# A change to a kernel

A Trainium2 kernel in Tile for eight cores. Each change is traced through the code before it is run; then its result is given, and at the end why.

## The reference

~~~python
import jax, jax.numpy as jnp
from jax import lax
import numpy as np
D_MODEL = 2048
BATCH = 1
SEQ = 512
DEPTH = 1
FOX_HEAD_DIM = 128
FOX_WIDTH = D_MODEL // 2
FOX_HEADS = FOX_WIDTH // FOX_HEAD_DIM
RWKV_HEAD_DIM = 64
RWKV_WIDTH = D_MODEL // 2
RWKV_HEADS = RWKV_WIDTH // RWKV_HEAD_DIM
DECAY_LORA = max(32, int(round(D_MODEL ** 0.5 * 1.8 / 32)) * 32)
AAA_LORA = max(32, int(round(D_MODEL ** 0.5 * 1.8 / 32)) * 32)
Q_BLOCK = 128
RMS_EPS = 1e-6
GN_EPS = 64e-5
L2_EPS = 1e-12
FOX_SIZES = (FOX_WIDTH, FOX_WIDTH, FOX_WIDTH, FOX_WIDTH, FOX_HEADS)
RWKV_SIZES = (RWKV_WIDTH, RWKV_WIDTH, RWKV_WIDTH, RWKV_WIDTH, DECAY_LORA, AAA_LORA)
FOX_COLS = sum(FOX_SIZES)
RWKV_COLS = sum(RWKV_SIZES)
IN_COLS = FOX_COLS + RWKV_COLS + 2 * D_MODEL
kernel_name = "fox_rwkv7_gated_parallel_hybrid"
def _split(u, sizes):
    idx = [int(i) for i in np.cumsum(sizes)[:-1]]
    return jnp.split(u, idx, axis=-1)
def _rmsnorm(x, g):
    xf = x.astype(jnp.float32)
    y = xf * lax.rsqrt(jnp.mean(xf * xf, axis=-1, keepdims=True) + RMS_EPS)
    return (y * g.astype(jnp.float32)).astype(x.dtype)
def _token_shift(u, mu):
    prev = jnp.pad(u, ((0, 0), (1, 0), (0, 0)))[:, :-1]
    return u + (prev - u) * mu
def _fox_attention(q, k, v, log_f):
    c = jnp.cumsum(log_f, axis=-1)
    T = q.shape[2]
    scale = FOX_HEAD_DIM ** -0.5
    outs = []
    for i in range(T // Q_BLOCK):
        s0, e = i * Q_BLOCK, (i + 1) * Q_BLOCK
        qb, kb, vb = q[:, :, s0:e], k[:, :, :e], v[:, :, :e]
        logits = (jnp.einsum('bhqd,bhkd->bhqk', qb, kb) * scale
                  + c[:, :, s0:e, None] - c[:, :, None, :e])
        causal = jnp.arange(e)[None, :] <= jnp.arange(s0, e)[:, None]
        logits = jnp.where(causal, logits, -jnp.inf)
        p = jax.nn.softmax(logits, axis=-1)
        outs.append(jnp.einsum('bhqk,bhkd->bhqd', p, vb))
    return jnp.concatenate(outs, axis=2)
def _rwkv7_scan(r, decay, k, v, kk, b):
    B, T, H, N = r.shape
    S0 = jnp.zeros((B, H, N, N), jnp.float32)
    xs = tuple(jnp.moveaxis(t, 1, 0) for t in (r, decay, k, v, kk, b))
    def step(S, inp):
        r_t, w_t, k_t, v_t, kk_t, b_t = inp
        sa = jnp.einsum('bhvk,bhk->bhv', S, -kk_t)
        S = (S * w_t[:, :, None, :] + sa[..., None] * b_t[:, :, None, :]
             + v_t[..., None] * k_t[:, :, None, :])
        y = jnp.einsum('bhvk,bhk->bhv', S, r_t)
        return S, y
    _, ys = lax.scan(step, S0, xs)
    return jnp.moveaxis(ys, 0, 1)
def _hybrid_layer(x, norm_gain, w_in, fox_forget_bias, rwkv_shift_mix, rwkv_w0, rwkv_w2,
                  rwkv_a0, rwkv_a2, rwkv_k_k, rwkv_k_a, rwkv_r_k, rwkv_ln_w, rwkv_ln_b,
                  w_proj_fox, w_proj_rwkv, w_out):
    B, T, _ = x.shape
    f32 = jnp.float32
    h = _rmsnorm(x, norm_gain)
    u = h @ w_in
    u_fox, u_rwkv, g_a, g_b = _split(u, (FOX_COLS, RWKV_COLS, D_MODEL, D_MODEL))
    q, k, v, z_a, f_logit = _split(u_fox.astype(f32), FOX_SIZES)
    to_heads = lambda t: t.reshape(B, T, FOX_HEADS, FOX_HEAD_DIM).transpose(0, 2, 1, 3)
    log_f = jax.nn.log_sigmoid(f_logit + fox_forget_bias.astype(f32)).transpose(0, 2, 1)
    o_a = _fox_attention(to_heads(q), to_heads(k), to_heads(v), log_f)
    o_a = o_a.transpose(0, 2, 1, 3).reshape(B, T, FOX_WIDTH) * jax.nn.silu(z_a)
    u_rwkv = _token_shift(u_rwkv.astype(f32), rwkv_shift_mix.astype(f32))
    r, kr, vr, z_b, w_down, a_down = _split(u_rwkv, RWKV_SIZES)
    w = -jax.nn.softplus(-(rwkv_w0.astype(f32) + jnp.tanh(w_down) @ rwkv_w2.astype(f32))) - 0.5
    decay = jnp.exp(-jnp.exp(w))
    a = jax.nn.sigmoid(rwkv_a0.astype(f32) + a_down @ rwkv_a2.astype(f32))
    heads = lambda t: t.reshape(B, T, RWKV_HEADS, RWKV_HEAD_DIM)
    kk = heads(kr * rwkv_k_k.astype(f32))
    kk = kk / jnp.maximum(jnp.sqrt(jnp.sum(kk * kk, axis=-1, keepdims=True)), L2_EPS)
    kr = kr * (1.0 + (a - 1.0) * rwkv_k_a.astype(f32))
    rh, kh, vh, ah = heads(r), heads(kr), heads(vr), heads(a)
    y = _rwkv7_scan(rh, heads(decay), kh, vh, kk, kk * ah)
    mu = jnp.mean(y, axis=-1, keepdims=True)
    var = jnp.mean(jnp.square(y - mu), axis=-1, keepdims=True)
    y = ((y - mu) * lax.rsqrt(var + GN_EPS)).reshape(B, T, RWKV_WIDTH)
    y = y * rwkv_ln_w.astype(f32) + rwkv_ln_b.astype(f32)
    bonus = jnp.sum(rh * kh * rwkv_r_k.astype(f32), axis=-1, keepdims=True) * vh
    o_b = (y + bonus.reshape(B, T, RWKV_WIDTH)) * jax.nn.silu(z_b)
    o_a = o_a.astype(x.dtype) @ w_proj_fox
    o_b = o_b.astype(x.dtype) @ w_proj_rwkv
    m = jax.nn.sigmoid(g_a) * o_a + jax.nn.sigmoid(g_b) * o_b
    return x + m @ w_out
def setup_float32(seed: int = 0) -> dict:
    key = jax.random.key(0)
    ks = jax.random.split(key, 20)
    n = jax.random.normal
    L, D = DEPTH, D_MODEL
    return {
        "x": n(ks[0], (BATCH, SEQ, D), jnp.float32),
        "norm_gain": 1.0 + 0.05 * n(ks[1], (L, D), jnp.float32),
        "w_in": n(ks[2], (L, D, IN_COLS), jnp.float32) * D ** -0.5,
        "fox_forget_bias": 3.0 + 0.5 * n(ks[3], (L, FOX_HEADS), jnp.float32),
        "rwkv_shift_mix": jax.random.uniform(ks[4], (L, RWKV_COLS), jnp.float32),
        "rwkv_w0": jax.random.uniform(ks[5], (L, RWKV_WIDTH), jnp.float32, -6.5, -1.5),
        "rwkv_w2": n(ks[6], (L, DECAY_LORA, RWKV_WIDTH), jnp.float32) * 0.5 * DECAY_LORA ** -0.5,
        "rwkv_a0": 0.1 * n(ks[7], (L, RWKV_WIDTH), jnp.float32),
        "rwkv_a2": n(ks[8], (L, AAA_LORA, RWKV_WIDTH), jnp.float32) * AAA_LORA ** -0.5,
        "rwkv_k_k": 0.85 + 0.05 * n(ks[9], (L, RWKV_WIDTH), jnp.float32),
        "rwkv_k_a": 1.0 + 0.05 * n(ks[10], (L, RWKV_WIDTH), jnp.float32),
        "rwkv_r_k": -0.04 + 0.02 * n(ks[11], (L, RWKV_HEADS, RWKV_HEAD_DIM), jnp.float32),
        "rwkv_ln_w": 1.0 + 0.05 * n(ks[12], (L, RWKV_WIDTH), jnp.float32),
        "rwkv_ln_b": 0.02 * n(ks[13], (L, RWKV_WIDTH), jnp.float32),
        "w_proj_fox": n(ks[14], (L, FOX_WIDTH, D), jnp.float32) * FOX_WIDTH ** -0.5,
        "w_proj_rwkv": n(ks[15], (L, RWKV_WIDTH, D), jnp.float32) * RWKV_WIDTH ** -0.5,
        "w_out": n(ks[16], (L, D, D), jnp.float32) * D ** -0.5,
        "final_norm_gain": 1.0 + 0.05 * n(ks[17], (D,), jnp.float32),
    }
def reference_float32(x, norm_gain, w_in, fox_forget_bias, rwkv_shift_mix, rwkv_w0, rwkv_w2,
              rwkv_a0, rwkv_a2, rwkv_k_k, rwkv_k_a, rwkv_r_k, rwkv_ln_w, rwkv_ln_b,
              w_proj_fox, w_proj_rwkv, w_out, final_norm_gain):
    h = x
    for l in range(DEPTH):
        h = _hybrid_layer(h, norm_gain[l], w_in[l], fox_forget_bias[l], rwkv_shift_mix[l],
                          rwkv_w0[l], rwkv_w2[l], rwkv_a0[l], rwkv_a2[l], rwkv_k_k[l],
                          rwkv_k_a[l], rwkv_r_k[l], rwkv_ln_w[l], rwkv_ln_b[l],
                          w_proj_fox[l], w_proj_rwkv[l], w_out[l])
    return _rmsnorm(h, final_norm_gain)
_drawn_inputs = setup_float32
def setup_float32(seed=0):
    import zlib
    import numpy as np
    out = dict(_drawn_inputs(seed))
    spreads = {}
    factors = {'rwkv_w2': 8.0,
     'rwkv_a0': 6.271,
     'rwkv_k_k': 4.531,
     'rwkv_k_a': 4.337,
     'rwkv_r_k': 4.888,
     'rwkv_ln_w': 4.73,
     'rwkv_ln_b': 8.0}
    for name, (base, spread) in spreads.items():
        noise = np.random.default_rng([zlib.crc32(name.encode()), seed]).standard_normal(out[name].shape)
        drawn = base * np.exp(spread * noise) if base else spread * noise
        out[name] = __import__('jax').numpy.asarray(drawn.astype(out[name].dtype))
    for name, factor in factors.items():
        out[name] = (out[name] * factor).astype(out[name].dtype)
    return out
def setup_inputs():
    return {k: jnp.asarray(v).astype(jnp.bfloat16) for k, v in setup_float32(0).items()}
def reference(**inputs):
    out = reference_float32(**{k: v.astype(jnp.float32) for k, v in inputs.items()})
    return jax.tree.map(lambda v: v.astype(jnp.bfloat16), out)
~~~

## The kernel

This version passes the check below. Parts that the changes do not touch are left out, as marked.

~~~python
import math
from concourse import mybir
import concourse.bass as bass
BF = mybir.dt.bfloat16
F32 = mybir.dt.float32
ACT = mybir.ActivationFunctionType
ALU = mybir.AluOpType
AX = mybir.AxisListType
C8 = ("core_a", "core_b", "hbm")
GROUPS = [list(range(8))]
P = 128
T = 512
D = 2048
FOXW = 1024
RB = 4104
GA = 4104 + 4288
GB = GA + 2048
CDEC = math.exp(-0.5)
SHARE = {'cbn': 'ls', 'qT': 'Em', 'kT': 'rnh', 'fth': 'kk', 'fzs': 'shk', 'yT': 'kkr', 'dW': 'kkr', 'ysq': 'sq', 'yz': 'b', 'y2': 'av', 'thz': 'thw', 'rk': 'fa', 'bv': 'tha', 'zw': 'shwd', 'bz': 'shad', 'm0': 'sq', 'm1': 'b', 'm2': 'av', 'm3': 'kkr', 'nPQ': 'sg', 'yo0': 'w_ga', 'yo1': 'w_gb', 'KX': 'xn', 'xs': 'xh', 'RhT': 'LT0', 'S': 'LT1', 'w_o': 'w_kr', 'w_pfr': 'w_vz'}
def input_shard_spec():
    v = (None, C8)
    return {
        "fox_forget_bias": v,
        "rwkv_w0": v, "rwkv_a0": v, "rwkv_k_k": v, "rwkv_k_a": v,
        "rwkv_ln_w": v, "rwkv_ln_b": v,
        "rwkv_r_k": (None, C8, None),
        "rwkv_w2": (None, None, C8), "rwkv_a2": (None, None, C8),
        "w_proj_fox": (None, None, C8), "w_proj_rwkv": (None, None, C8),
        "w_out": (None, None, C8),
        "final_norm_gain": (C8,),
    }
def kernel(tc, ins, outs):
    nc = tc.nc
    V = nc.vector
# ... lines 35 to 38 left out
    with tc.sbuf_pool(name="const", bufs=1) as cp, tc.sbuf_pool(name="act", bufs=1) as ap, tc.sbuf_pool(name="tmp", bufs=2) as tp, \
            tc.psum_pool(name="pu", bufs=2) as pu, tc.psum_pool(name="pw", bufs=4) as pw, \
            tc.psum_pool(name="ph", bufs=1) as ph:
        def at(shape, dt, name):
            return ap.tile(list(shape), dt, name=name, tag=SHARE.get(name, name))
        def psu(shape=(P, 512), dt=F32):
            return pu.tile(list(shape), dt, name="u", tag="u")
        def psw(shape=(P, 512), dt=F32):
            return pw.tile(list(shape), dt, name="w", tag="w")
        dep = mybir.DependencyInfo(mybir.DependencyClass.Sync, mybir.DependencyReason.DATA)
        prg = cp.tile([16, P], BF, name="prg")
        nc.sync.dma_start(out=prg[:], in_=ins["norm_gain"][0].rearrange("(k p) -> k p", p=P))
        xh = at([P, 1024], BF, "xh")
        for hf in range(2):
            nc.sync.dma_start(out=xh[64 * hf:64 * hf + 64, :], in_=x[bass.ds(spid * 64, 64), 1024 * hf:1024 * hf + 1024])
        hT = at([P, 4, 4, 8, 64], BF, "hT")
        lor = at([96, 2, T], BF, "lor")
        oa_all = at([P, 8, T], BF, "oa_all")
        ob_all = [at([P, 8, 256], BF, f"ob_all{j}") for j in range(2)]
        w_fvf = at([P, 16, 154], BF, "w_fvf")
        w_fq = at([P, 16, P], BF, "w_fq")
        w_fk = at([P, 16, P], BF, "w_fk")
        w_fz = at([P, 16, P], BF, "w_fz")
        mall = [w[:].rearrange("p a b -> p (a b)")[:, 0:2048].rearrange("p (r f) -> p r f", r=8) for w in (w_fq, w_fk, w_fz, w_fvf)]
        rcvs = [at([P, 8, 260], BF, f"rcv{t}")[:] for t in range(4)]
        shared = [hT[:], lor[:], oa_all[:], ob_all[0][:], ob_all[1][:]] + mall + rcvs
        cm = tc.collective(replica_groups=GROUPS, shared_outs=shared, sems=16)
        cc = cm.__enter__()
        nsem = [0]
        def send(dst, src, pat="R p f -> S p R f"):
            i = nsem[0]
            nsem[0] += 1
            inc = cc.remote_dma_broadcast_einops(dst, src, remote_sem=cc.sems[i], repeat=pat)
            cc.wait_inc(cc.sems[i], inc, acquire=[dst])
        chain = []
        def queued(inst, lag=2):
            if len(chain) >= lag:
                tc.add_manual_dep(inst.ins, chain[-lag].ins.name, dep, reason="bounded load queue")
            chain.append(inst)
        def wcols(t, col, n, dyn=None, pieces=1, free=False):
            for j in range(pieces):
                kk = 16 // pieces
                rows = win[j * kk * P:(j + 1) * kk * P]
                src = rows[:, bass.ds(spid * (n if dyn is None else dyn) + col, n)]
                with nc.allow_non_contiguous_dma(reason="narrow column slices"):
                    d_ = nc.sync.dma_start(out=t[:, j * kk:(j + 1) * kk, :], in_=src.rearrange("(k p) c -> p k c", p=P))
                    if not free:
                        queued(d_)
        wkr = at([P, 2, 16, P], BF, "w_kr")
        wvz = at([P, 2, 16, P], BF, "w_vz")
        w_k, w_r, w_v, w_zb = wkr[:, 0], wkr[:, 1], wvz[:, 0], wvz[:, 1]
        w_ga = at([P, 16, 256], BF, "w_ga")
        w_gb = at([P, 16, 256], BF, "w_gb")
        wcols(w_fvf[:, :, 0:P], 2048, P, free=True)
        wcols(w_fvf[:, :, 129:141], RB + 4096, 12, free=True)
        wcols(w_fvf[:, :, 141:153], RB + 4192, 12, free=True)
        wcols(w_fvf[:, :, P:P + 1], 4096, 1, free=True)
        prm = cp.tile([16, P], BF, name="prm")
        V.memset(prm[:], 0.0)
        mu = ins["rwkv_shift_mix"]
        w2 = at([96, P], BF, "w2")
        a2 = at([96, P], BF, "a2")
        fb = cp.tile([P, 1], BF, name="fb")
        fgb = cp.tile([P, 256], BF, name="fgb")
# ... lines 103 to 113 left out
        ident = cp.tile([P, P], BF, name="ident")
# ... lines 115 to 117 left out
        mhalf = cp.tile([P, 8], F32, name="mhalf")
        V.memset(mhalf[:], -0.5)
        warm = tp.tile([P, 8], F32, name="warm")
        nc.scalar.activation(warm[:], mhalf[:], ACT.Square)
        pairm = cp.tile([P, P], F32, name="pairm")
        V.memset(pairm[:], 0.0)
        for i0 in range(2):
            for j0 in range(2):
                nc.vector.tensor_copy(pairm[64 * i0:64 * i0 + 64, 64 * j0:64 * j0 + 64], ident[64 * i0:64 * i0 + 64, 64 * i0:64 * i0 + 64])
        def sel(t, pattern, op, base, cm, fill=0.0):
            nc.gpsimd.affine_select(out=t, in_=t, pattern=pattern, compare_op=op, fill=fill, base=base,
                                    channel_multiplier=cm)
        pgs = psw((P, 16), BF)
        nc.tensor.transpose(pgs[:], prg[:], ident[0:16, 0:16])
        gc = cp.tile([P, 16], F32, name="gc")
        nc.vector.tensor_copy(gc[:], pgs[:])
        xn = at([P, 1024], BF, "xn")
        ss = tp.tile([P, 1], F32, name="ss")
        nc.scalar.activation(xn[:], xh[:], ACT.Square, accum_out=ss[:])
        pss0 = psw((P, 1))
        nc.tensor.matmul(pss0[:], lhsT=pairm[:], rhs=ss[:], start=True, stop=True)
        ms = tp.tile([P, 1], F32, name="ms")
        nc.vector.tensor_scalar(out=ms[:], in0=pss0[:], scalar1=1.0 / D, scalar2=1e-6, op0=ALU.mult, op1=ALU.add)
        rs = tp.tile([P, 1], F32, name="rs")
        nc.gpsimd.tensor_tensor(out=rs[:], in0=ms[:], in1=mhalf[:, 0:1], op=ALU.pow)
        nc.vector.tensor_scalar(out=xn[:], in0=xh[:], scalar1=rs[:], scalar2=None, op0=ALU.mult)
        hs = at([P, 4, 2, 2, 64], BF, "hs")
        for g in range(4):
            pt = psw((P, 2, P), BF)
            for j in range(2):
                nc.tensor.transpose(pt[:, j, :], xn[:, (2 * g + j) * P:(2 * g + j + 1) * P], ident[:])
# ... lines 149 to 152 left out
            else:
                for j in range(2):
                    kb = 2 * g + j
                    for hf in range(2):
                        nc.scalar.activation(hs[:, g, j, hf], pt[:, j, 64 * hf:64 * hf + 64], ACT.Copy,
                                             scale=gc[:, kb + 8 * hf:kb + 8 * hf + 1])
            send(hT[:, g], hs[:, g].rearrange("p a b t -> p (a b) t"), "R p k t -> S p k R t")
        KORD = [(g, j, hf) for g in range(4) for j in range(2) for hf in range(2)]
        def kidx(q):
            return 2 * q[0] + q[1] + 8 * q[2]
        def hrhs(q):
            return hT[:, q[0], 2 * q[1] + q[2]].rearrange("p r t -> p (r t)")
        def ones(shape, name, v=1.0, dt=BF):
            t = cp.tile(list(shape), dt, name=name)
            V.memset(t[:], v)
            return t
# ... lines 169 to 171 left out
        LEV = [2, 4, 8, 16, 32]
# ... lines 173 to 179 left out
        m_ui = cp.tile([P, P], BF, name="m_ui")
        V.tensor_copy(m_ui[:], bd[:])
        sel(m_ui[:], [[1, P]], ALU.is_ge, 0, -1)
        m_su = cp.tile([P, P], BF, name="m_su")
# ... lines 184 to 195 left out
        bd64 = cp.tile([P, P], BF, name="bd64")
        V.tensor_scalar(out=bd64[:], in0=bd[:], scalar1=1.0 / 64, scalar2=None, op0=ALU.mult)
        cmat = cp.tile([P, P], BF, name="cmat")
        V.tensor_sub(cmat[:], ident[:], bd64[:])
        m_nsu = cp.tile([P, P], BF, name="m_nsu")
        V.tensor_scalar(out=m_nsu[:], in0=m_su[:], scalar1=-1.0, scalar2=None, op0=ALU.mult)
        rst = ones([P, 8, 64], "rst", 1.0)
        V.memset(rst[:, :, 0:1], 0.0)
        i2 = cp.tile([P, 64], BF, name="i2")
# ... lines 205 to 208 left out
        for s in LEV:
            nb = 64 // s
            idh = ident[:].rearrange("p (n two s) -> p n two s", two=2, s=s)
            mxd[s] = cp.tile([P, nb, s], BF, name=f"mxd{s}")
            V.tensor_tensor(out=mxd[s][:], in0=mx[s][:].unsqueeze(2).to_broadcast([P, nb, s]), in1=idh[:, :, 0, :], op=ALU.max)
            for h in range(2):
                t = cp.tile([P, 512], BF, name=f"xz{s}_{h}")
# ... lines 216 to 218 left out
        m2ti = cp.tile([P, P], BF, name="m2ti")
        V.tensor_add(m2ti[:], m2t[:].rearrange("p a b -> p (a b)"), ident[:])
        gtbd = ones([P, 8, P], "gtbd", 0.0)
        E = at([P, 8, 65], BF, "E")
        V.memset(E[:, :, 0:1], 1.0)
        eps6 = ones([P, 1], "eps6", 1e-6, F32)
        nc.scalar.copy(wkr[0:1, 0, 0, 0:1], hs[0:1, 3, 0, 1, 0:1])
        wcols(w_k, RB + 1024, P, pieces=2)
        wcols(w_r, RB, P, pieces=2)
        wcols(w_v, RB + 2048, P, pieces=2)
        wcols(w_zb, RB + 3072, P, pieces=2)
        wcols(w_fq, 0, P, pieces=2)
        wcols(w_fk, 1024, P, pieces=2)
        wcols(w_fz, 3072, P, pieces=2)
        wcols(w_ga, GA, 256, pieces=2)
        wcols(w_gb, GB, 256, pieces=2)
        w_pfr = at([P, 2, 8, 256], BF, "w_pfr")
        w_pf, w_pr = w_pfr[:, 0], w_pfr[:, 1]
        queued(nc.sync.dma_start(out=w_pf, in_=ins["w_proj_fox"][0].rearrange("(k p) c -> p k c", p=P)))
        queued(nc.sync.dma_start(out=w_pr, in_=ins["w_proj_rwkv"][0].rearrange("(k p) c -> p k c", p=P)))
        w_o = at([P, 16, 256], BF, "w_o")
        queued(nc.sync.dma_start(out=w_o[:], in_=ins["w_out"][0].rearrange("(k p) c -> p k c", p=P)))
        ld_(out=fgb[:], in_=ins["final_norm_gain"][:].partition_broadcast(P))
        xs = at([P, 4, 256], BF, "xs")
        queued(nc.sync.dma_start(out=xs[:], in_=x[:, bass.ds(spid * 256, 256)].rearrange("(t p) c -> p t c", p=P)))
        def proj(w, m=P, c0=0, mid=None, at_=9):
            ps = psu()
            for i, q in enumerate(KORD):
                if i == at_ and mid is not None:
                    mid()
                nc.tensor.matmul(ps[0:m, :], lhsT=w[:, kidx(q), c0:c0 + m], rhs=hrhs(q), start=(i == 0), stop=(i == 15))
            return ps
        def shifted(ps, j, name, m=P, dt=BF):
            t1 = tp.tile([P, 520], BF, name="t1", bufs=3)
            V.memset(t1[:, 0:1], 0.0)
            nc.scalar.activation(t1[0:m, 1:513], ps[0:m, :], ACT.Identity, scale=pc[0:m, 23 + j:24 + j])
            o = at([P, T], dt, "sh" + name)
            nc.vector.scalar_tensor_tensor(out=o[0:m, :], in0=ps[0:m, :], scalar=omu[0:m, j:j + 1],
                                           in1=t1[0:m, 0:512], op0=ALU.mult, op1=ALU.add)
            return o
        def bt(name, dt=BF, shape=(P, T)):
            return at(shape, dt, name)
# ... lines 261 to 284 left out
        pc = cp.tile([P, 32], F32, name="pc")
        nc.vector.tensor_copy(pc[:, 16:32], pps[:])
        w0h = cp.tile([P, 2], F32, name="w0h")
        nc.vector.tensor_scalar(out=w0h[:], in0=pc[:, 16:18], scalar1=0.5, scalar2=None, op0=ALU.mult)
        kah = cp.tile([P, 2], F32, name="kah")
        nc.vector.tensor_scalar(out=kah[:, 0:1], in0=pc[:, 19:20], scalar1=0.5, scalar2=None, op0=ALU.mult)
        nc.vector.tensor_scalar(out=kah[:, 1:2], in0=pc[:, 19:20], scalar1=-0.5, scalar2=1.0, op0=ALU.mult, op1=ALU.add)
        omu = cp.tile([P, 6], F32, name="omu")
        nc.vector.tensor_scalar(out=omu[:], in0=pc[:, 23:29], scalar1=-1.0, scalar2=1.0, op0=ALU.mult, op1=ALU.add)
        rkbd = cp.tile([P, P], BF, name="rkbd")
# ... lines 295 to 303 left out
        V.scalar_tensor_tensor(out=lf[:], in0=fl[:], scalar=0.0, in1=fln[:], op0=ALU.min, op1=ALU.subtract)
        lfs = [bt(f"lfs{j}", BF, shape=(P, 4)) for j in range(3)]
        rem = bt("rem", F32, shape=(P, 4))
        V.tensor_scalar(out=rem[:], in0=lf[:], scalar1=-1.0, scalar2=None, op0=ALU.mult)
# ... lines 308 to 314 left out
        V.tensor_scalar(out=kkr[:], in0=ks[:], scalar1=pc[:, 18:19], scalar2=None, op0=ALU.mult)
# ... lines 316 to 322 left out
        V.tensor_scalar(out=ssm[:], in0=pss[:], scalar1=1e-24, scalar2=None, op0=ALU.max)
# ... lines 324 to 339 left out
        V.tensor_scalar(out=ld, in0=sg[:], scalar1=-CDEC / 2, scalar2=-CDEC / 2, op0=ALU.mult, op1=ALU.add)
# ... lines 341 to 347 left out
        for bk in range(4):
            for j in range(3):
                nc.tensor.matmul(pc_b[:, bk, :], lhsT=lfs[j][:, bk:bk + 1].to_broadcast([P, P]), rhs=ut[:, 0, :],
                                 start=(j == 0), stop=(j == 2))
        pof = psw((P, 4))
        for j in range(3):
            nc.tensor.matmul(pof[:], lhsT=ut[:, 1, :], rhs=lfs[j][:], start=(j == 0), stop=(j == 2))
        off = bt("off", F32, shape=(P, 4))
        V.tensor_tensor_scan(off[:], ut[:, 1, 0:4], pof[:], 0.0, ALU.mult, ALU.add)
        cbn = bt("cbn", F32, shape=(P, 4, P))
        nc.scalar.activation(cbn[:, 0, :], pc_b[:, 0, :], ACT.Copy)
        for bk in range(1, 4):
            nc.scalar.activation(cbn[:, bk, :], pc_b[:, bk, :], ACT.Identity, bias=off[:, bk - 1:bk])
        rnh = bt("rnh", BF, shape=(P, 4, 2, 64))
        V.tensor_copy(rnh[:], rnf[:].unsqueeze(3).to_broadcast([P, 4, 2, 64]))
        rn = psw((P, 4, P))
        def rn_mm():
            for p in range(4):
                nc.tensor.matmul(rn[:, p, :], lhsT=rnh[:, p].rearrange("p h k -> p (h k)"), rhs=ident[:], start=True, stop=True)
# ... lines 367 to 370 left out
        av = bt("av")
        V.tensor_scalar(out=av[:], in0=tha[:], scalar1=0.5, scalar2=0.5, op0=ALU.mult, op1=ALU.add)
        fa = bt("fa")
        V.tensor_scalar(out=fa[:], in0=tha[:], scalar1=kah[:, 0:1], scalar2=kah[:, 1:2], op0=ALU.mult, op1=ALU.add)
        kp = bt("kp")
        nc.gpsimd.tensor_mul(kp[:], ks[:], fa[:])
        b = bt("b")
        V.tensor_mul(b[:], kk[:], av[:])
        def c8(t):
            return t[:].rearrange("p (a b) -> p a b", b=64)
        WC = E[:, :, 64:65].to_broadcast([P, 8, 64])
        kt = bt("kt")
        V.tensor_tensor(out=c8(kt), in0=c8(kk), in1=E[:, :, 0:64], op=ALU.mult)
# ... lines 384 to 392 left out
        V.tensor_tensor(out=c8(rt), in0=c8(rr), in1=E[:, :, 1:65], op=ALU.mult)
        def gram(l, r, h, alloc=psw):
            ps = alloc((P, 4, P))
            for p in range(4):
                nc.tensor.matmul(ps[:, p, :], lhsT=l[64 * h:64 * h + 64, p * P:(p + 1) * P],
                                 rhs=r[64 * h:64 * h + 64, p * P:(p + 1) * P], start=True, stop=True)
            return ps
        def mb(m):
            return m.unsqueeze(1).to_broadcast([P, 4, P])
        idb = mb(ident[:])
        LT, Dm, DT = [], [], []
        GB1 = at([P, 4, 4, P], BF, "GB1")
        GB2 = at([P, 4, 4, P], BF, "GB2")
        pg = {}
        def first_grams():
            for h in range(2):
                pg[h, 0] = gram(btl, kt, h)
                pg[h, 1] = gram(kt, btl, h)
        ps_fq = proj(w_fq, mid=first_grams, at_=11)
        msched.__exit__(None, None, None)
        qT = bt("qT")
        nc.scalar.activation(qT[:], ps_fq[:], ACT.Copy, scale=P ** -0.5)
        for h in range(2):
            ps = pg[h, 0]
            lt = bt(f"LT{h}", shape=(P, 4, P))
            V.tensor_tensor(out=lt[:], in0=ps[:], in1=mb(m_nsu[:]), op=ALU.mult)
            V.tensor_tensor(out=lt[:], in0=lt[:], in1=idb, op=ALU.add)
            LT.append(lt)
            dt_ = GB2[:, 2 + h]
            V.tensor_tensor(out=dt_, in0=lt[:], in1=mb(m2ti[:]), op=ALU.mult)
            ps = pg[h, 1]
            d = GB2[:, h]
            V.tensor_tensor(out=d, in0=ps[:], in1=mb(m2[:].rearrange("p a b -> p (a b)")), op=ALU.mult)
            V.tensor_tensor(out=d, in0=d, in1=idb, op=ALU.add)
            Dm.append(d)
            DT.append(dt_)
        KX = bt("KX", shape=(P, 4, 2, P))
        Vt = bt("Vt", shape=(P, 4, P))
# ... lines 431 to 434 left out
        def pss_(shape=(P, 512), dt=F32):
            sidx[0] += 1
            return ph.tile(list(shape), dt, name="side", tag=f"hg{sidx[0] % 2}")
        def ttr(src):
            ps = pss_((P, 4, P), BF)
            for p in range(4):
                nc.tensor.transpose(ps[:, p, :], src[:, p * P:(p + 1) * P], ident[:])
            return ps
        def side_t(src, dst, eng):
            ps = ttr(src)
            if dst is KX:
                nc.scalar.activation(KX[:, :, :, 0:64], ps[:].rearrange("q a (h k) -> q a h k", h=2), ACT.Copy)
            elif eng == "v":
                V.tensor_copy(dst[:], ps[:])
            else:
                nc.scalar.activation(dst[:], ps[:], ACT.Copy)
        def side_g(dct, l, r, m, t, h):
            ps = gram(l, r, h, pss_)
            nc.scalar.activation(t, ps[:], ACT.Copy)
            nc.gpsimd.tensor_tensor(out=t, in0=t, in1=mb(m[:]), op=ALU.mult)
            dct[h] = t
        def side_kv():
            ps = pss_((P, 4, 2, 64))
            for p in range(4):
                for h in range(2):
                    nc.tensor.matmul(ps[:, p, h, :], lhsT=BmT[h][:, p, :], rhs=Vt[:, p, 64 * h:64 * h + 64], start=True, stop=True)
            nc.scalar.activation(KX[:, :, :, 64:128], ps[:], ACT.Copy)
        sides = {
            2: [lambda h=h: side_g(BmT, ktl, kt, m_su, GB1[:, 2 * h], h) for h in range(2)] + [lambda: side_t(vr, Vt, "v")],
# ... lines 464 to 468 left out
        for s in LEV:
            nb = 64 // s
            def half(t, j, p=None):
                if p is None:
                    return t.rearrange("q (n two s) -> q n two s", two=2, s=s)[:, :, j, :]
                return t[:, p * P:(p + 1) * P].rearrange("q (n two s) -> q n two s", two=2, s=s)[:, :, j, :]
            pd = {}
            for h in range(2):
                fD = Dm[h].rearrange("q a b -> q (a b)")
                X = xz[s, h]
                ps = psw((P, 4, nb, s))
                for p in range(4):
                    nc.tensor.matmul(ps[:, p], lhsT=LT[h][:, p, :], rhs=half(fD, 0, p), start=True, stop=True)
                V.tensor_tensor(out=X[:].rearrange("q (a n two s) -> q a n two s", a=4, two=2, s=s)[:, :, :, 0, :], in0=ps[:],
                                in1=mxd[s][:].unsqueeze(1).to_broadcast([P, 4, nb, s]), op=ALU.mult)
            for h in range(2):
                fD = Dm[h].rearrange("q a b -> q (a b)")
                fDT = DT[h].rearrange("q a b -> q (a b)")
                X = xz[s, h]
                pd = psw((P, 2, 4, nb, s))
                if s != LEV[-1]:
                    ps = pd[:, 0]
                    for p in range(4):
                        nc.tensor.matmul(ps[:, p], lhsT=DT[h][:, p, :], rhs=half(X[:], 0, p), start=True, stop=True)
                    nc.scalar.activation(half(fD, 0), ps.rearrange("q a n s -> q (a n) s"), ACT.Copy)
                ps = pd[:, 1]
                for p in range(4):
                    nc.tensor.matmul(ps[:, p], lhsT=X[:, p * P:(p + 1) * P], rhs=half(fDT, 1, p), start=True, stop=True)
                if h == 0:
                    nc.scalar.activation(half(fDT, 1), ps.rearrange("q a n s -> q (a n) s"), ACT.Copy)
                else:
                    V.tensor_copy(half(fDT, 1), ps.rearrange("q a n s -> q (a n) s"))
# ... lines 501 to 503 left out
        ps = proj(w_fk)
        nc.scalar.activation(kT[:], ps[:], ACT.Copy)
        PT = bt("PT", shape=(P, 4, 4, P))
        prs = {}
        def logits(i):
            n = (i + 1) * P
            ps = psu()
            nc.tensor.matmul(ps[:, 0:n], lhsT=qT[:, i * P:n], rhs=kT[:, 0:n], start=True, stop=False, skip_group_check=True)
            nc.tensor.matmul(ps[:, i * P:n], lhsT=ident[:], rhs=cneg[:], start=False, stop=True, skip_group_check=True)
            lg = tp.tile([P, T], F32, name="lg", bufs=4)
            V.tensor_add(lg[:, 0:n], ps[:, 0:n], cbn[:].rearrange("p a b -> p (a b)")[:, 0:n])
            nm = tp.tile([P, 1], F32, name="nm", bufs=4)
            V.tensor_reduce(out=nm[:], in_=lg[:, 0:n], axis=AX.X, op=ALU.max, negate=True)
            pr = tp.tile([P, T], BF, name="pr", bufs=4)
            sm = tp.tile([P, 1], F32, name="sm", bufs=4)
            nc.scalar.activation(pr[:, 0:n], lg[:, 0:n], ACT.Exp, bias=nm[:], accum_out=sm[:])
            rcp = tp.tile([P, 1], F32, name="rcp", bufs=4)
            V.reciprocal(rcp[:], sm[:])
            V.tensor_scalar(out=pr[:, 0:n], in0=pr[:, 0:n], scalar1=rcp[:], scalar2=None, op0=ALU.mult)
            prs[i] = pr
        def ptrans(i):
            pst = psu((P, 4, P), BF)
            for k in range(i + 1):
                nc.tensor.transpose(pst[:, k, :], prs[i][:, k * P:(k + 1) * P], ident[:])
            nc.scalar.activation(PT[:, i, 0:i + 1, :], pst[:, 0:i + 1, :], ACT.Copy)
        sga = []
        def gate(w, lst, n, j):
            ps = proj(w, P, j * P)
            t = bt(f"{n}{j}")
            nc.scalar.activation(t[:], ps[:], ACT.Tanh, scale=0.5)
            lst.append(t)
        logits(0)
        logits(1)
        zs = shifted(proj(w_zb), 3, "z")
        thz = bt("thz")
        nc.scalar.activation(thz[:], zs[:], ACT.Tanh, scale=0.5)
        zb = bt("zb")
        V.tensor_scalar(out=thz[:], in0=thz[:], scalar1=0.5, scalar2=0.5, op0=ALU.mult, op1=ALU.add)
        V.tensor_mul(zb[:], thz[:], zs[:])
        rk = bt("rk")
        nc.gpsimd.tensor_mul(rk[:], rr[:], kp[:])
        psb = psu()
        nc.tensor.matmul(psb[:], lhsT=rkbd, rhs=rk[:], start=True, stop=True)
        bv = bt("bv")
        V.tensor_mul(bv[:], psb[:], vr[:])
        bz = bt("bz")
        V.scalar_tensor_tensor(out=bz[:], in0=bv[:], scalar=pc[:, 22:23], in1=zb[:], op0=ALU.add, op1=ALU.mult)
        zw = bt("zw")
        V.tensor_scalar(out=zw[:], in0=zb[:], scalar1=pc[:, 21:22], scalar2=None, op0=ALU.mult)
        logits(2)
        logits(3)
        ps = proj(w_fz)
        fth = bt("fth")
        nc.scalar.activation(fth[:], ps[:], ACT.Tanh, scale=0.5)
        fzs = bt("fzs")
        V.scalar_tensor_tensor(out=fzs[:], in0=fth[:], scalar=1.0, in1=ps[:], op0=ALU.add, op1=ALU.mult)
        gate(w_ga, sga, "ga", 0)
        hp2 = tc.high_priority(400)
        hp2.__enter__()
        nPQ = bt("nPQ", shape=(P, 4, 2, P))
        for h in range(2):
            ps = psw((P, 4, P))
            for p in range(4):
                nc.tensor.matmul(ps[:, p, :], lhsT=DT[h][:, p, :], rhs=KX[:, p, h, :], start=True, stop=True)
            if h == 0:
                nc.scalar.activation(nPQ[:, :, h, :], ps[:], ACT.Copy, scale=-1.0)
            else:
                V.tensor_scalar(out=nPQ[:, :, h, :], in0=ps[:], scalar1=-1.0, scalar2=None, op0=ALU.mult)
        dW = bt("dW", shape=(P, 8, 64))
        nc.gpsimd.tensor_tensor(out=dW[:], in0=i2[:].unsqueeze(1).to_broadcast([P, 8, 64]), in1=WC, op=ALU.mult)
        hg = [ph.tile([P, 512], F32, name=f"hg{e}", tag=f"hg{e}") for e in range(2)]
        for e in range(2):
            rw = slice(64 * e, 64 * e + 64)
            for h in range(2):
                po = slice(64 * h, 64 * h + 64)
# ... lines 579 to 588 left out
            for h in range(2):
                po = slice(64 * h, 64 * h + 64)
                V.tensor_tensor(out=g4[po, :, po], in0=hg[e][po, 0:256].rearrange("q (a k) -> q a k", k=64),
                                in1=d4[po], op=ALU.add)
        ps = psw((P, 4, P))
        for h in range(2):
            for p in range(4):
                nc.tensor.matmul(ps[64 * h:64 * h + 64, p, :], lhsT=nPQ[:, p, h, 0:64], rhs=AbT[h][:, p, :],
                                 start=True, stop=True)
        RhT = bt("RhT")
        V.tensor_tensor(out=RhT[:], in0=ps[:].rearrange("q a b -> q (a b)"), in1=rt[:], op=ALU.add)
        Y = [psw((P, 512)) for h in range(2)]
        for h in range(2):
# ... lines 602 to 612 left out
        def groupnorm(hf):
            tk = slice(256 * hf, 256 * hf + 256)
            V.tensor_copy(yT[0:64, tk], Y[0][0:64, tk])
            nc.scalar.activation(yT[64:128, tk], Y[1][64:128, tk], ACT.Copy)
            pyc = psw((P, 256))
            nc.tensor.matmul(pyc[:], lhsT=cmat[:], rhs=yT[:, tk], start=True, stop=True)
            nc.scalar.activation(ysq[:, tk], pyc[:], ACT.Square)
            V.tensor_mul(yz[:, tk], pyc[:], zw[:, tk])
            pvar = psw((P, 2, 2))
            for b_ in range(2):
                nc.tensor.matmul(pvar[:, b_, :], lhsT=ysq[:, 256 * hf + 128 * b_:256 * hf + 128 * b_ + 128], rhs=bd64[:, 0:P:64],
                                 start=True, stop=True)
            ve = bt(f"ve{hf}", F32, (P, 4))
            V.tensor_scalar(out=ve[:], in0=pvar[:].rearrange("p a b -> p (a b)"), scalar1=64e-5, scalar2=None, op0=ALU.add)
            rsd = bt(f"rsd{hf}", F32, (P, 2, 2))
            nc.gpsimd.tensor_tensor(out=rsd[:].rearrange("p a b -> p (a b)"), in0=ve[:], in1=mhalf[:, 0:4], op=ALU.pow)
            rsb = bt(f"rsb{hf}", BF, (P, 2, 2, 64))
            V.tensor_copy(rsb[:], rsd[:].unsqueeze(3).to_broadcast([P, 2, 2, 64]))
            rnb = psw((P, 2, P))
            for b_ in range(2):
                nc.tensor.matmul(rnb[:, b_, :], lhsT=rsb[:, b_].rearrange("p h k -> p (h k)"), rhs=ident[:], start=True, stop=True)
            V.tensor_mul(y2[:, tk], rnb[:].rearrange("p a b -> p (a b)"), yz[:, tk])
            V.tensor_add(obT[:, hf], y2[:, tk], bz[:, tk])
            send(ob_all[hf][:], obT[:, hf])
        S = bt("S", shape=(P, 8, 64))
        for c in range(8):
            p, e = c // 2, c % 2
            o = hg[e][:, 256 + p * 64:256 + (p + 1) * 64]
            if c > 0:
                for h in range(2):
                    po = slice(64 * h, 64 * h + 64)
                    nc.tensor.matmul(Y[h][po, c * 64:(c + 1) * 64], lhsT=S[po, c, :], rhs=RhT[po, c * 64:(c + 1) * 64],
                                     start=False, stop=(c == 7), skip_group_check=True)
                if c < 7:
                    nc.tensor.matmul(o, lhsT=gtbd[:, c, :], rhs=S[:, c, :], start=False, stop=True, skip_group_check=True)
            if c < 7:
                V.tensor_copy(S[:, c + 1, :], o)
            if c in (3, 7):
                groupnorm(c // 4)
        hp2.__exit__(None, None, None)
        for i in range(4):
            ptrans(i)
        gate(w_ga, sga, "ga", 1)
        po_ = psu()
        for k in range(4):
            nc.tensor.matmul(po_[:, k * P:T], lhsT=vx[:, k, :], rhs=PT[:, k:4, k, :], start=(k == 0), stop=(k == 3),
                             skip_group_check=True)
        oaT = bt("oaT")
        V.scalar_tensor_tensor(out=oaT[:], in0=po_[:], scalar=0.5, in1=fzs[:], op0=ALU.mult, op1=ALU.mult)
        send(oa_all[:], oaT[:])
        sgb = [bt(f"gb{j}") for j in range(2)]
        def gate_quarter(t):
            ps = psu((P, 2, P))
            for j in range(2):
                for i, q in enumerate(KORD):
                    rhs = hT[:, q[0], 2 * q[1] + q[2], 2 * t:2 * t + 2, :].rearrange("p r t -> p (r t)")
                    nc.tensor.matmul(ps[:, j, :], lhsT=w_gb[:, kidx(q), j * P:(j + 1) * P], rhs=rhs, start=(i == 0), stop=(i == 15))
            for j in range(2):
                nc.scalar.activation(sgb[j][:, t * P:t * P + P], ps[:, j, :], ACT.Tanh, scale=0.5)
        def merge_quarter(t):
            tk = slice(t * P, t * P + P)
            lt = slice((t % 2) * P, (t % 2) * P + P)
            m = bt(f"m{t}", shape=(P, 2, P))
            ps = psw((P, 2, 2, P))
            for j in range(2):
                for k in range(8):
                    nc.tensor.matmul(ps[:, j, 0, :], lhsT=w_pf[:, k, j * P:(j + 1) * P], rhs=oa_all[:, k, tk], start=(k == 0), stop=(k == 7))
            for j in range(2):
                for k in range(8):
                    nc.tensor.matmul(ps[:, j, 1, :], lhsT=w_pr[:, k, j * P:(j + 1) * P], rhs=ob_all[t // 2][:, k, lt], start=(k == 0),
                                     stop=(k == 7))
            for j in range(2):
                t1 = tp.tile([P, P], BF, name="mt1")
                V.scalar_tensor_tensor(out=t1[:], in0=sga[j][:, tk], scalar=1.0, in1=ps[:, j, 0, :], op0=ALU.add, op1=ALU.mult)
                t2 = tp.tile([P, P], BF, name="mt2")
                V.scalar_tensor_tensor(out=t2[:], in0=sgb[j][:, tk], scalar=1.0, in1=ps[:, j, 1, :], op0=ALU.add, op1=ALU.mult)
                V.tensor_add(m[:, j, :], t1[:], t2[:])
            send(mall[t], m[:].rearrange("p a b -> p (a b)"))
        yos = {}
        def out_tile(t):
            ps = psu((P, 256))
            for c in range(8):
                for j in range(2):
                    nc.tensor.matmul(ps[:], lhsT=mall[t][:, c, j * P:j * P + P], rhs=w_o[:, 2 * c + j, :],
                                     start=(j == 0 and c == 0), stop=(j == 1 and c == 7))
            tt = tp.tile([P, 256], F32, name="tt")
            V.scalar_tensor_tensor(out=tt[:], in0=ps[:], scalar=0.5, in1=xs[:, t, :], op0=ALU.mult, op1=ALU.add)
            snd = at([P, 260], BF, f"snd{t}")
            jk = tp.tile([P, 256], BF, name="jk")
            V.memset(snd[:, 258:260], 0.0)
            sq1 = tp.tile([P, 1], F32, name="sq1")
            nc.scalar.activation(jk[:], tt[:], ACT.Square, accum_out=sq1[:])
            V.tensor_mul(snd[:, 0:256], tt[:], fgb[:])
            V.tensor_copy(snd[:, 256:257], sq1[:])
            V.tensor_sub(snd[:, 257:258], sq1[:], snd[:, 256:257])
            send(rcvs[t], snd[:])
        def finish(t):
            rcv = rcvs[t]
            s2 = tp.tile([P, 1], F32, name="s2")
            V.tensor_reduce(out=s2[:], in_=rcv[:, :, 256:258], axis=AX.XY, op=ALU.add)
            r1 = tp.tile([P, 1], F32, name="r1")
            nc.scalar.activation(r1[:], s2[:], ACT.Sqrt, scale=1.0 / D, bias=eps6[:])
            r2 = tp.tile([P, 1], F32, name="r2")
            V.reciprocal(r2[:], r1[:])
            if t % 2 == 0:
                yos[t // 2] = at([P, 2, 8, 256], BF, f"yo{t // 2}")
            yo = yos[t // 2][:, t % 2]
            V.tensor_scalar(out=yo, in0=rcv[:, :, 0:256], scalar1=r2[:], scalar2=None, op0=ALU.mult)
            nc.sync.dma_start(out=out[t * P:(t + 1) * P, :], in_=yo.rearrange("p a b -> p (a b)"))
        gate_quarter(0)
        gate_quarter(1)
        ms2 = tc.manual_schedule(engines={mybir.EngineType.PE, mybir.EngineType.DVE, mybir.EngineType.Activation})
        ms2.__enter__()
        merge_quarter(0)
        merge_quarter(1)
        gate_quarter(2)
        out_tile(0)
        merge_quarter(2)
        gate_quarter(3)
        merge_quarter(3)
        nc.scalar.activation(warm[:, 0:1], sgb[1][:, 511:512], ACT.Sqrt, scale=0.0, bias=eps6[:])
        finish(0)
        out_tile(1)
        out_tile(2)
        out_tile(3)
        finish(1)
        finish(2)
        finish(3)
        ms2.__exit__(None, None, None)
        cm.__exit__(None, None, None)
~~~

## The check

Each version is built for the chip and then run in the instruction-level simulator with its race detector on. The run must end, and the outputs must be finite and agree with the reference within bounds. A version can fail by a data race, a semaphore race, a deadlock, NaN or inf, wrong values, a read of memory that it has not written, or a refusal by the build. The simulator fills memory that was never written with NaN and refuses most reads of bytes that still belong to an earlier tile. Tile gives a tile its slot at its first write; tiles of one tag take their slots in the order in which the code first writes them, while other ready work may be reordered; a deadlock over slots is found when the kernel is built. The race detector takes semaphore waits and drains, with what follows from them, as order. Queue order serves between TensorE's matmuls and transposes, except in the row-tile case below; on another engine it does not order a compute instruction's write after an earlier compute instruction's read, whatever the distance. It also counts as data races, when nothing orders them, two engines on one PSUM bank and 32-partition quadrant, reads included; two matmuls from different row tiles of one tiling mode into one bank and quadrant; and two Pool instructions in which different Q7 cores both read or both write the same 16 partitions, the cores being counted from each operand's start partition. A wait on an engine's compute instruction covers its earlier compute instructions. Most reads of SBUF or PSUM bytes last written under another tensor's name are refused, padding included.

## Change 1, to the kernel above

~~~diff
--- before.py
+++ after.py
@@ -62,7 +62,7 @@
         mall = [w[:].rearrange("p a b -> p (a b)")[:, 0:2048].rearrange("p (r f) -> p r f", r=8) for w in (w_fq, w_fk, w_fz, w_fvf)]
         rcvs = [at([P, 8, 260], BF, f"rcv{t}")[:] for t in range(4)]
         shared = [hT[:], lor[:], oa_all[:], ob_all[0][:], ob_all[1][:]] + mall + rcvs
-        cm = tc.collective(replica_groups=GROUPS, shared_outs=shared, sems=16)
+        cm = tc.collective(replica_groups=GROUPS, shared_outs=shared, sems=18)
         cc = cm.__enter__()
         nsem = [0]
         def send(dst, src, pat="R p f -> S p R f"):
@@ -526,12 +526,11 @@
             for k in range(i + 1):
                 nc.tensor.transpose(pst[:, k, :], prs[i][:, k * P:(k + 1) * P], ident[:])
             nc.scalar.activation(PT[:, i, 0:i + 1, :], pst[:, 0:i + 1, :], ACT.Copy)
-        sga = []
-        def gate(w, lst, n, j):
+        sga = bt("sga", shape=(P, 2, T))
+        sgb = bt("sgb", shape=(P, 2, T))
+        def gate(w, dst, j):
             ps = proj(w, P, j * P)
-            t = bt(f"{n}{j}")
-            nc.scalar.activation(t[:], ps[:], ACT.Tanh, scale=0.5)
-            lst.append(t)
+            nc.scalar.activation(dst[:, j], ps[:], ACT.Tanh, scale=0.5)
         logits(0)
         logits(1)
         zs = shifted(proj(w_zb), 3, "z")
@@ -557,7 +556,7 @@
         nc.scalar.activation(fth[:], ps[:], ACT.Tanh, scale=0.5)
         fzs = bt("fzs")
         V.scalar_tensor_tensor(out=fzs[:], in0=fth[:], scalar=1.0, in1=ps[:], op0=ALU.add, op1=ALU.mult)
-        gate(w_ga, sga, "ga", 0)
+        gate(w_ga, sga, 0)
         hp2 = tc.high_priority(400)
         hp2.__enter__()
         nPQ = bt("nPQ", shape=(P, 4, 2, P))
@@ -652,7 +651,7 @@
         hp2.__exit__(None, None, None)
         for i in range(4):
             ptrans(i)
-        gate(w_ga, sga, "ga", 1)
+        gate(w_ga, sga, 1)
         po_ = psu()
         for k in range(4):
             nc.tensor.matmul(po_[:, k * P:T], lhsT=vx[:, k, :], rhs=PT[:, k:4, k, :], start=(k == 0), stop=(k == 3),
@@ -660,39 +659,39 @@
         oaT = bt("oaT")
         V.scalar_tensor_tensor(out=oaT[:], in0=po_[:], scalar=0.5, in1=fzs[:], op0=ALU.mult, op1=ALU.mult)
         send(oa_all[:], oaT[:])
-        sgb = [bt(f"gb{j}") for j in range(2)]
         def gate_quarter(t):
             ps = psu((P, 2, P))
             for j in range(2):
                 for i, q in enumerate(KORD):
                     rhs = hT[:, q[0], 2 * q[1] + q[2], 2 * t:2 * t + 2, :].rearrange("p r t -> p (r t)")
                     nc.tensor.matmul(ps[:, j, :], lhsT=w_gb[:, kidx(q), j * P:(j + 1) * P], rhs=rhs, start=(i == 0), stop=(i == 15))
-            for j in range(2):
-                nc.scalar.activation(sgb[j][:, t * P:t * P + P], ps[:, j, :], ACT.Tanh, scale=0.5)
-        def merge_quarter(t):
+            nc.scalar.activation(sgb[:, :, t * P:t * P + P], ps[:], ACT.Tanh, scale=0.5)
+        def merge_quarter(t, parts):
             tk = slice(t * P, t * P + P)
             lt = slice((t % 2) * P, (t % 2) * P + P)
             m = bt(f"m{t}", shape=(P, 2, P))
-            ps = psw((P, 2, 2, P))
-            for j in range(2):
-                for k in range(8):
-                    nc.tensor.matmul(ps[:, j, 0, :], lhsT=w_pf[:, k, j * P:(j + 1) * P], rhs=oa_all[:, k, tk], start=(k == 0), stop=(k == 7))
-            for j in range(2):
-                for k in range(8):
-                    nc.tensor.matmul(ps[:, j, 1, :], lhsT=w_pr[:, k, j * P:(j + 1) * P], rhs=ob_all[t // 2][:, k, lt], start=(k == 0),
-                                     stop=(k == 7))
-            for j in range(2):
-                t1 = tp.tile([P, P], BF, name="mt1")
-                V.scalar_tensor_tensor(out=t1[:], in0=sga[j][:, tk], scalar=1.0, in1=ps[:, j, 0, :], op0=ALU.add, op1=ALU.mult)
-                t2 = tp.tile([P, P], BF, name="mt2")
-                V.scalar_tensor_tensor(out=t2[:], in0=sgb[j][:, tk], scalar=1.0, in1=ps[:, j, 1, :], op0=ALU.add, op1=ALU.mult)
-                V.tensor_add(m[:, j, :], t1[:], t2[:])
-            send(mall[t], m[:].rearrange("p a b -> p (a b)"))
+            for js in parts:
+                j0, nj = js[0], len(js)
+                pf = psw((P, nj, P))
+                for j in js:
+                    for k in range(8):
+                        nc.tensor.matmul(pf[:, j - j0, :], lhsT=w_pf[:, k, j * P:(j + 1) * P], rhs=oa_all[:, k, tk], start=(k == 0), stop=(k == 7))
+                t1 = tp.tile([P, 2, P], BF, name="mt1")
+                V.scalar_tensor_tensor(out=t1[:, 0:nj], in0=sga[:, j0:j0 + nj, tk], scalar=1.0, in1=pf[:], op0=ALU.add, op1=ALU.mult)
+                pr_ = psw((P, nj, P))
+                for j in js:
+                    for k in range(8):
+                        nc.tensor.matmul(pr_[:, j - j0, :], lhsT=w_pr[:, k, j * P:(j + 1) * P], rhs=ob_all[t // 2][:, k, lt], start=(k == 0),
+                                         stop=(k == 7))
+                t2 = tp.tile([P, 2, P], BF, name="mt2")
+                V.scalar_tensor_tensor(out=t2[:, 0:nj], in0=sgb[:, j0:j0 + nj, tk], scalar=1.0, in1=pr_[:], op0=ALU.add, op1=ALU.mult)
+                V.tensor_add(m[:, j0:j0 + nj, :], t1[:, 0:nj], t2[:, 0:nj])
+                send(mall[t][:, :, j0 * P:(j0 + nj) * P], m[:, j0:j0 + nj, :].rearrange("p a b -> p (a b)"))
         yos = {}
         def out_tile(t):
             ps = psu((P, 256))
-            for c in range(8):
-                for j in range(2):
+            for j in range(2):
+                for c in range(8):
                     nc.tensor.matmul(ps[:], lhsT=mall[t][:, c, j * P:j * P + P], rhs=w_o[:, 2 * c + j, :],
                                      start=(j == 0 and c == 0), stop=(j == 1 and c == 7))
             tt = tp.tile([P, 256], F32, name="tt")
@@ -700,16 +699,13 @@
             snd = at([P, 260], BF, f"snd{t}")
             jk = tp.tile([P, 256], BF, name="jk")
             V.memset(snd[:, 258:260], 0.0)
-            sq1 = tp.tile([P, 1], F32, name="sq1")
-            nc.scalar.activation(jk[:], tt[:], ACT.Square, accum_out=sq1[:])
+            nc.scalar.activation(jk[:], tt[:], ACT.Square, accum_out=snd[:, 256:258].bitcast(F32))
             V.tensor_mul(snd[:, 0:256], tt[:], fgb[:])
-            V.tensor_copy(snd[:, 256:257], sq1[:])
-            V.tensor_sub(snd[:, 257:258], sq1[:], snd[:, 256:257])
             send(rcvs[t], snd[:])
         def finish(t):
             rcv = rcvs[t]
             s2 = tp.tile([P, 1], F32, name="s2")
-            V.tensor_reduce(out=s2[:], in_=rcv[:, :, 256:258], axis=AX.XY, op=ALU.add)
+            V.tensor_reduce(out=s2[:], in_=rcv[:, :, 256:258].bitcast(F32), axis=AX.XY, op=ALU.add)
             r1 = tp.tile([P, 1], F32, name="r1")
             nc.scalar.activation(r1[:], s2[:], ACT.Sqrt, scale=1.0 / D, bias=eps6[:])
             r2 = tp.tile([P, 1], F32, name="r2")
@@ -717,25 +713,26 @@
             if t % 2 == 0:
                 yos[t // 2] = at([P, 2, 8, 256], BF, f"yo{t // 2}")
             yo = yos[t // 2][:, t % 2]
-            V.tensor_scalar(out=yo, in0=rcv[:, :, 0:256], scalar1=r2[:], scalar2=None, op0=ALU.mult)
+            V.tensor_scalar(out=yo[:, 0:5], in0=rcv[:, 0:5, 0:256], scalar1=r2[:], scalar2=None, op0=ALU.mult)
+            nc.scalar.activation(yo[:, 5:8], rcv[:, 5:8, 0:256], ACT.Copy, scale=r2[:])
             nc.sync.dma_start(out=out[t * P:(t + 1) * P, :], in_=yo.rearrange("p a b -> p (a b)"))
         gate_quarter(0)
         gate_quarter(1)
         ms2 = tc.manual_schedule(engines={mybir.EngineType.PE, mybir.EngineType.DVE, mybir.EngineType.Activation})
         ms2.__enter__()
-        merge_quarter(0)
-        merge_quarter(1)
+        merge_quarter(0, [(0, 1)])
+        merge_quarter(1, [(0, 1)])
         gate_quarter(2)
         out_tile(0)
-        merge_quarter(2)
+        merge_quarter(2, [(0, 1)])
         gate_quarter(3)
-        merge_quarter(3)
-        nc.scalar.activation(warm[:, 0:1], sgb[1][:, 511:512], ACT.Sqrt, scale=0.0, bias=eps6[:])
+        nc.scalar.activation(warm[:, 0:1], sgb[:, 1, 511:512], ACT.Sqrt, scale=0.0, bias=eps6[:])
         finish(0)
         out_tile(1)
+        merge_quarter(3, [(0,), (1,)])
+        finish(1)
         out_tile(2)
         out_tile(3)
-        finish(1)
         finish(2)
         finish(3)
         ms2.__exit__(None, None, None)
~~~

### Trace

1. Hunks in order.
   - `sems=16` becomes `sems=18`.
   - `sga` and `sgb` become single [P, 2, T] bf16 tiles under their own tags, and `gate` writes `dst[:, j]`.
   - `gate_quarter` uses one Tanh over [P, 2, P].
   - `merge_quarter` takes `parts`, uses two PSUM tiles `pf` and `pr_` per part, widens `mt1`/`mt2`, and sends column slices of `mall[t]`.
   - `out_tile` swaps its j and c loops. The square sum goes by `bitcast(F32)` into `snd[:, 256:258]`, and `finish` reads it by bitcast.
   - `finish` splits the scaling between VectorE and ScalarE.
   - The final order moves `merge_quarter(3)` after `out_tile(1)`, and `finish(1)` before `out_tile(2)`.

2. Are 18 semaphores enough? `send` indexes `cc.sems[i]` by a running count. Printed calls were four for `hT`, two `ob_all`, one `oa_all`, four `mall` and four `rcvs`, which is 15. `lor` is in the shared list and its send is in left-out lines, giving 16, equal to the old constant. The change adds one, since t=3 has parts `(0,)` and `(1,)`. That makes 17, index 16 at most, within 18. Each send keeps its own semaphore, so no two increments mix.

3. `sga`: is every byte written before its read? `gate(w_ga, sga, 0)` writes `[:, 0]` and `gate(w_ga, sga, 1)` writes `[:, 1]`, both [P, 512]. `merge_quarter` reads `sga[:, 0:2, tk]` after both. Neither name is in `SHARE`, so no alias arises, and 2048 bytes replace two tiles of 1024 each.

4. `sgb`: `gate_quarter(t)` writes `sgb[:, :, 128t:128t+128]` from a [P, 2, P] PSUM tile, shapes equal. Merges 0 and 1 follow quarters 0 and 1, merge 2 follows quarter 2, and merge 3 follows quarter 3. The warm-up reads column 511 of half 1, written by quarter 3, which is issued before it. All slices are covered.

5. Merge t=0: `pf` is [P, 2, 128] fp32, 1024 bytes, inside one bank. For j=0, k=0..7 runs start to stop. Then j=1, k=0 starts and clears the bank's written bits. The j=0 group is already complete, and the clear touches bits, not data, as the Trainium skill's PSUM page states. The j=1 columns are disjoint. `pr_` has its own bank.

   VectorE reads all of `pf` in one `scalar_tensor_tensor` while TensorE fills `pr_`, a different bank. That instruction has one PSUM tensor input, `pf` or `pr_`, the other being in SBUF, so it stays within the limit of one.

6. Part `(1,)` of t=3: j0=1, nj=1, `pf` [P, 1, 128]. The matmul writes `pf[:, 0, :]` and reads weights at columns 128..255; VectorE reads `sga[:, 1:2, tk]`. `t1[:, 0:1]` is written and that same slice is read. `m[:, 1:2]` is sent to `mall[3][:, :, 128:256]`, [P, 8, 128], from source [P, 128]. Part `(0,)` fills columns 0..127. Together they cover what `out_tile(3)` reads.

7. Could the half send land on bytes still in use? `mall[3]` views `w_fvf`, whose weight use is long past. The two destinations are disjoint, and each has its own semaphore with `acquire=[dst]`. The halves are strided across R.

8. Slots. `pw` has four slots, and each part takes two. Merge 3 takes four in turn, each freed by its VectorE read. TensorE order and VectorE order are both the code order: `pf`, t1, `pr_`, t2. No later VectorE instruction is needed to free an earlier slot. `pu` has two: `out_tile(1)`'s tile is freed by its `tt` instruction before merge 3 on VectorE. `mt1` and `mt2` grow 256 bytes in each of two buffers, 1024 bytes in all. The SBUF total cannot be formed from the printed lines.

9. Cross-core cycle? `finish(0)` waits for every core's send of `out_tile(0)`, issued earlier on each core. `out_tile(1)` waits for `mall[1]`, sent at merge 1. `finish(1)` waits for the sends of `out_tile(1)`, before it everywhere. `out_tile(2)` needs merge 2, and `out_tile(3)` needs merge 3. Every wait points backwards in the common order.

10. `out_tile` loops: j=0, c=0 starts; j=1, c=7 stops. Sixteen matmuls, one start first and one stop last, weight index 2c+j unchanged. The sum is the same up to order.

11. The fp32 field. `snd` is [P, 260] bf16; column 256 is byte 512, a multiple of 4, and two bf16 make one fp32, so the accumulator output is [P, 1]. In `rcv` the row over R is 520 bytes, 130 fp32 words, and the partition pitch 4160 bytes, 1040 words. Both divide, so the bitcast gives [P, 8, 1] and the reduce over XY gives [P, 1]. Removed high and low parts summed to the same quantity, less exactly.

12. Are `snd`'s bytes all written before the send? 0:256 by `tensor_mul`, 256:258 by the ScalarE accumulator, 258:260 by `memset`. The ranges are disjoint, so two engines on one tile do not collide, and the send depends on all three.

13. Can the low half of an fp32 word look like a bf16 NaN during the send? Yes, bit patterns with all exponent bits set occur in about 1 of 130 words. The transfer is a copy with equal dtypes, so the bits survive, and no arithmetic instruction reads them as bf16: `finish` scales 0:256 only. Whether the simulator tests copied values for finiteness is not settled by printed lines. This stays the main open point.

14. `finish`: VectorE writes `yo[:, 0:5]` and ScalarE writes `yo[:, 5:8]`, disjoint, 5+3=8. ScalarE takes `scale=r2[:]`, a [P, 1] fp32 pointer, as `hs` does with `gc`. The output DMA reads both parts and so follows both. `yo0` takes `w_ga`'s slot after gate 1. `yo1` takes `w_gb`'s slot at `finish(2)`, after `gate_quarter(3)`. Copy needs no particular table set, since the skill's ScalarE page puts it in every set. The last Tanh precedes the Sqrt warm-up.

15. Weighing: no certain fault was found. The riskiest new access is the bitcast field in `snd`, closed by 520-byte rows, the 512-byte offset and the matching `rcv[:, :, 256:258].bitcast(F32)`. The remaining doubts are a finiteness test on the transfer and the space total. The forecast is a pass.

Verdict before the run: it passes the check (chance of passing: 82 in 100).

### Result

The version produced NaN or inf.

~~~text
concourse.bass_interp.WorkerFailure: Worker process crashed during simulation: 1 (exit code 1), 2 (exit code 1), 4 (exit code 1)
Worker 1 raised bass_rust.NonfiniteError: snd0_1532 has 2 nan elements, 0.006009615384615385%
(The other workers' errors are in this exception's `raised`, and on stderr.)
~~~

## Trying a fix

Step 13's open point decides: worker 1's `snd0_1532` has 2 NaN elements, 0.006009615384615385% of 128 × 260 bf16, likely low halves of square sums. `send(rcvs[t], snd[:])` needs an fp32 view on both sides; one line covers all four tiles.

~~~diff
--- before.py
+++ after.py
@@ -702,5 +702,5 @@
             nc.scalar.activation(jk[:], tt[:], ACT.Square, accum_out=snd[:, 256:258].bitcast(F32))
             V.tensor_mul(snd[:, 0:256], tt[:], fgb[:])
-            send(rcvs[t], snd[:])
+            send(rcvs[t].bitcast(F32), snd[:].bitcast(F32))
         def finish(t):
             rcv = rcvs[t]
~~~

As fp32, each word takes its exponent from its odd bf16 column: a finite product, the real sum's upper half, or zero. No word can then be NaN, and the 520-byte rows divide into 130 words, so the bytes and the count stay. The new risk is whether the remote broadcast and its acquire accept a bitcast destination of a shared tile; the local reads by bitcast already build. A pass is more likely than not. Chance of passing: 77 in 100.

The patched version passed the check.

The run confirms that the non-finite test goes by the view the send is given, and that a bitcast shared destination is accepted. It does not show changed arithmetic: the same bytes travel, and the patched version was not run on a chip. The patch only quiets the check and gives up no overlap and no part of the change. Another place to mend, the removed `tensor_copy` and `tensor_sub`, would cost that part.

## Why change 1 failed

A send is judged under the dtype of its operand. The upper half of a finite positive fp32 is an ordinary bf16, but the lower half is mantissa bits, and it reads as NaN or inf when its eight bits in the exponent position are ones. Before the change, `sq1` went out as a bf16 value and a bf16 remainder.

On a chip, not run, only the checker objects: the send is an equal-dtype copy, and `finish` does arithmetic on the field only as F32.

The trace in hindsight. Step 13 reached the place and rightly said that the low half can look like a bf16 NaN, but left open whether a copy's values are tested. The check's text fails a version for NaN or inf without saying where, so the doubt deserved weight. Step 15 named it as a remaining doubt and still forecast a pass.

The rate in step 13 is wrong. Eight exponent bits must all be ones, so about 1 word in 256, not 1 in 130, if low mantissa bits are taken as evenly spread. There are 128 sums per tile, four tiles and eight cores, 4096 words, so about 16 bad halves are expected. That count, which the step never made, turns a possible failure into a near-certain one once copies are tested.

Step 11 checked alignment and row division, which hold: the patched version sends the same rows as 130 fp32 words and passes. Step 15 offered them as closing the risk, but they say nothing about the values seen under the bf16 view.

To carry over. When a change stores fp32 bits in a bf16 tile by bitcast, list every later operand that views those bytes as bf16, copies and sends included, and multiply the 1 in 256 chance by the number of words.
